# A change to a kernel

A Trainium2 kernel in Tile. Each change is traced through the code before it is run; then its result is given, and at the end why.

## The inputs

From the reference program:

~~~python
D_MODEL = 1024
BATCH = 1
SEQ = 1024
DEPTH = 1
ATTN_HEADS = 4
HEAD_DIM = 64
V_HEAD_DIM = 2 * HEAD_DIM
ATTN_WIDTH = ATTN_HEADS * V_HEAD_DIM
QK_WIDTH = ATTN_HEADS * 2 * HEAD_DIM
ROT_DIM = HEAD_DIM // 4
ROPE_THETA = 500000.0
Q_BLOCK = 128
LAMBDA_INIT_SCALE = 0.1
SSM_WIDTH = D_MODEL // 2
SSM_GROUP = 16
SSM_GROUPS = SSM_WIDTH // SSM_GROUP
SSM_STATE = 64
DT_MIN = 1e-3
DT_MAX = 1e-1
EPS = 1e-6
IN_SIZES = (QK_WIDTH, QK_WIDTH, ATTN_WIDTH, ATTN_WIDTH, SSM_WIDTH, SSM_WIDTH, D_MODEL, D_MODEL)
IN_WIDTH = sum(IN_SIZES)
IN_OFFSETS = tuple(int(o) for o in np.cumsum(IN_SIZES)[:-1])
kernel_name = "hybrid_diffattn_s5_encoder_block"
~~~

The reference program's inputs, by name, type and shape:

~~~text
x: float32 [1, 1024, 1024]
c: float32 [1, 1024]
positions: int32 [1, 1024]
w_ada: float32 [1, 1024, 3072]
b_ada: float32 [1, 3072]
g_pre: float32 [1, 1024]
w_in: float32 [1, 1024, 5120]
lam_qk: float32 [1, 4, 64]
g_subln: float32 [1, 128]
ssm_lam_re: float32 [1, 2, 32, 64]
ssm_lam_im: float32 [1, 2, 32, 64]
ssm_log_dt: float32 [1, 2, 32]
ssm_b_re: float32 [1, 2, 32, 64, 16]
ssm_b_im: float32 [1, 2, 32, 64, 16]
ssm_c_re: float32 [1, 2, 32, 16, 64]
ssm_c_im: float32 [1, 2, 32, 16, 64]
ssm_d: float32 [1, 512]
w_glu: float32 [1, 512, 512]
b_glu: float32 [1, 512]
w_up_attn: float32 [1, 512, 1024]
w_up_ssm: float32 [1, 512, 1024]
w_out: float32 [1, 1024, 1024]
g_final: float32 [1024]
~~~

## The kernel

This version passes the check below. Parts that the changes do not touch are left out, as marked.

~~~python
import math
from collections import deque
from contextlib import ExitStack
import concourse.bass as bass
import concourse.tile as tile
from concourse import mybir
from concourse._compat import with_exitstack
F32 = mybir.dt.float32
F32R = mybir.dt.float32r
I32 = mybir.dt.int32
AF = mybir.ActivationFunctionType
ALU = mybir.AluOpType
AX = mybir.AxisListType
PSUM = bass.MemoryType.PSUM
DRAM = bass.MemoryType.DRAM
P = 128
D = 1024
S = 1024
KD = D // P
T = 8
# ... lines 21 to 30 left out
START = (
    "q0 i q1 a0 q2 v0 s0 q3 s1 t00 a1 g0 q4 t01 e00V g1 v1 t10 e01A t11 g2 q5 s2 s3 w4 t20 a2 e10A v2 t21 "
    "e11A t30 s4 q6 t31 s5 t40 e20A e31V e21A t41 c0 p0 q7 c0 c0 c0 a3 t50 c0 d4 e30A v3 k0 e40A t51 e41A "
    "s6 p1 e50A x0 e51A c1 c1 h00 c1 t60 H0 c1 d5 t61 e60V k1 H1 s7 m0000 x1 e61A t70 L0 W3 h10 t71 X "
# ... lines 35 to 62 left out
):
    nc = tc.nc
    V, A, G, PE, SP = nc.vector, nc.scalar, nc.gpsimd, nc.tensor, nc.sync
    def tt(o, a, b, op, e=None):
        (e or V).tensor_tensor(out=o, in0=a, in1=b, op=op)
    def mul(o, a, b, e=None):
        tt(o, a, b, ALU.mult, e)
    def add(o, a, b, e=None):
# ... lines 71 to 73 left out
    def ts(o, a, s1, s2, op0, op1=None, e=None):
        if op1 is None:
# ... lines 76 to 78 left out
    def stt(o, a, s, b, op0, op1):
        V.scalar_tensor_tensor(out=o, in0=a, scalar=s, in1=b, op0=op0, op1=op1)
    def act(o, i, f, **kw):
        A.activation(out=o, in_=i, func=f, **kw)
    def f32(ap):
        return ap.bitcast(F32)
    def split(hi, lo, src, lo_eng=None):
        act(hi, src, AF.Copy)
        sub(lo, src, f32(hi), lo_eng)
    pp = ctx.enter_context(tc.tile_pool(name="pp", bufs=1, side="left"))
    ps_mm = ctx.enter_context(tc.tile_pool(name="ps_mm", bufs=2, space=PSUM, side="left"))
    dr = ctx.enter_context(tc.tile_pool(name="dr", bufs=1, space=DRAM))
    cst = pp.tile([P, C_W], F32, name="cst")
    ident = cst[:, C_ID:C_ID + P]
    ones = pp.tile([P, 1], F32, name="ones")
    cols = pp.tile([P, 48], F32, name="cols")
    lamc = pp.tile([P, 1], F32, name="lamc")
    silc = pp.tile([P, KD], F32, name="silc")
    CC, CG, CB, CBG, CSUB = 0, 8, 16, 40, 44
# ... lines 98 to 103 left out
    ofd = dr.tile([4, P, S], F32, name="ofd")
    gad = dr.tile([8, P, S], F32, name="gad")
    zad = dr.tile([4, P, S], F32, name="zad")
# ... lines 107 to 114 left out
    for b in range(4):
        plan.append((w0, OU + b * P, 8))
    for b in range(4):
        plan.append((w0, OZS + b * P, 8))
    for b in range(4):
        plan.append((w0, OZA + b * P, 8))
    for m in range(8):
        plan.append((w0, OGS + m * P, 8))
    for m in range(GA1):
        plan.append((w0, OGA + m * P, 8))
    for n in range(2):
        plan.append((w_glu[0], n * 2 * P, 4))
    for m in range(4):
        plan.append((w_up_ssm[0], m * 2 * P, 4))
    for o in (OQ, OK, OV):
        plan.append((w0, o, 8))
    for h in range(1, 4):
        for o in (OQ, OK, OV):
            plan.append((w0, o + h * P, 8))
    for m in range(GA1, 8):
        plan.append((w0, OGA + m * P, 8))
    for m in range(4):
        plan.append((w_up_attn[0], m * 2 * P, 4))
    w_state = {"load": 0, "split": 0, "get": 0, "eng": V}
    w_raw, w_hl = {}, {}
    def w_load(t=None):
# ... lines 141 to 145 left out
        if t is None:
            t = pp.tile([P, 8 * P], F32, tag="wr", bufs=2, name="wr")
        SP.dma_start(out=t[:].rearrange("p (k n) -> p k n", k=k), in_=src[:, c0:c0 + n].rearrange("(k p) n -> p k n", p=P))
        w_raw[i] = t
        w_state["load"] += 1
    def w_split():
        i = w_state["split"]
# ... lines 153 to 155 left out
        h = pp.tile([P, 8 * P], F32R, tag="wh", bufs=2, name="wh")
        l = pp.tile([P, 8 * P], F32R, tag="wl", bufs=2, name="wl")
        split(h, l, r, w_state["eng"])
        k = plan[i][2]
        w_hl[i] = tuple(t[:].rearrange("p (k n) -> p k n", k=k) for t in (h, l))
        w_state["split"] += 1
    def w_get(c0=None):
        i = w_state["get"]
        assert c0 is None or plan[i][1] == c0, (i, plan[i][1], c0)
        while w_state["load"] <= i:
            w_load()
        while w_state["split"] <= i:
# ... lines 168 to 170 left out
    def w_ahead():
        i = w_state["get"]
        while w_state["split"] <= min(i, len(plan) - 1):
            while w_state["load"] <= w_state["split"]:
# ... lines 175 to 180 left out
        for hf in range(2):
# ... lines 182 to 196 left out
    def run_all(g):
        for _ in g:
            pass
    def drive(main, fill):
        budget = 0.0
        for q in main:
            budget += q or 0.1
            while budget > 0:
                w = next(fill, None)
                if w is None:
# ... lines 207 to 212 left out
    def rr_merge(*gs):
        gs = list(gs)
        while gs:
            for g in list(gs):
                if next(g, gs) is gs:
# ... lines 218 to 220 left out
    def rsqrt_gen(pool, ss, n, scale, tg, res):
# ... lines 222 to 225 left out
        res.append(y)
        ts(v, ss, scale, EPS, ALU.mult, ALU.add)
# ... lines 228 to 232 left out
        for _ in range(3):
            mul(t, y, y)
            yield
            stt(t, t, -0.5, v, ALU.mult, ALU.mult)
            yield
            stt(y, t, 1.5, y, ALU.add, ALU.mult)
            yield
    def exp_precise(pool, dst, src, n, tg="ex"):
# ... lines 241 to 251 left out
        stt(r, k, -LN2HI, xc, ALU.mult, ALU.add)
        yield
        stt(r, k, -LN2LO, r, ALU.mult, ALU.add)
# ... lines 255 to 258 left out
        for n, q in enumerate((720, 120, 24, 6, 2, 1)):
            stt(p, p, 1.0 / q, r, ALU.add, ALU.mult)
# ... lines 261 to 269 left out
    def sincos(pool, s, co, th, n):
# ... lines 271 to 274 left out
        for sh in (16, 6, 0):
# ... lines 276 to 280 left out
            for pc in (p1, p2, p3):
                stt(r, k, -pc, src, ALU.mult, ALU.add)
# ... lines 283 to 293 left out
        for q1, q2 in ((-5040, -40320), (120, 720), (-6, -24)):
            stt(s, s, 1.0 / q1, w, ALU.add, ALU.mult)
            stt(co, co, 1.0 / q2, w, ALU.add, ALU.mult)
            yield
        stt(s, s, 1.0, r, ALU.add, ALU.mult)
        stt(co, co, 0.5, w, ALU.add, ALU.mult)
        yield
        for _ in range(2):
            ts(k, co, -1.0, 1.0, ALU.mult, ALU.add)
            stt(co, s, 2.0, s, ALU.mult, ALU.mult)
            yield
            stt(s, s, 2.0, k, ALU.mult, ALU.mult)
# ... lines 306 to 315 left out
    def limit(g, n):
        for _ in range(n):
            if next(g, g) is g:
                return
            yield
    def bc(ap, axis, shape):
        return ap.unsqueeze(axis).to_broadcast(shape)
    def startup():
# ... lines 324 to 326 left out
        xq = tc.alloc_tile_pool(name="xq", bufs=1, side="right")
# ... lines 328 to 342 left out
        def load_x(t):
            xt.append(xq.tile([P, D], F32, tag="x", bufs=T, name="x"))
            SP.dma_start(out=xt[t], in_=xv[t])
        def load_wa(k):
# ... lines 347 to 349 left out
            for a in range(2):
                SP.dma_start(out=w[:, :, a], in_=wav[:, :, a * D + k * P:a * D + k * P + P])
        SP.dma_start(out=cst, in_=cst_in)
# ... lines 353 to 359 left out
        A.dma_start(out=rows[CSUB:CSUB + 1, :], in_=g_subln)
# ... lines 361 to 373 left out
        for q in range(4):
            G.dma_start(out=dd[32 * q:32 * q + 32], in_=dv[q].partition_broadcast(32))
        G.dma_start(out=lq, in_=lam_qk[0].partition_broadcast(P))
# ... lines 377 to 389 left out
            V.tensor_copy(out=pr, in_=pr_.pop("ps")[:, 0:96].rearrange("p (a g) -> p a g", a=3))
# ... lines 391 to 411 left out
        def csq(o_r, o_i, i_r, i_i, t):
            mul(t, i_i, i_i)
            mul(o_r, i_r, i_r)
            stt(o_i, i_r, 2.0, i_i, ALU.mult, ALU.mult)
# ... lines 416 to 430 left out
        def seed(tab, m):
            G.memset(tab[:, 0, 0], 1.0)
            G.memset(tab[:, 1, 0], 0.0)
# ... lines 434 to 437 left out
        def params_b():
            mag, sn, co, lr, li, den = (small[k] for k in ("mag", "sn", "co", "lr", "li", "den"))
            are, aim = sb("are"), sb("aim")
# ... lines 441 to 473 left out
            def e_pow():
                cur = (co, sn)
                t0 = sb("et0")
                for q in range(8):
# ... lines 478 to 480 left out
                    if q >= 2:
                        es.append(nxt)
                    if q == 1:
                        half.append(nxt)
# ... lines 485 to 491 left out
            for _ in rr_merge(coef(), w_tab(), e_pow(), r8_gen()):
# ... lines 493 to 516 left out
            for _ in rr_merge(r_tab(tb), h_tab(tc_), f_gen()):
# ... lines 518 to 520 left out
            mul(dd, dd, bc(cst[:, C_EYE:C_EYE + 16], 1, [P, 8, 16]), G)
            yield
        def put_tabs():
# ... lines 524 to 526 left out
            act(wt[0:64], small["wn"][0:64], AF.Copy)
            act(wt[64:P], small["wn"][64:P, :, ::-1, :], AF.Copy)
            yield 4.0
            for dst, nm in ((rb, "rbn"), (ra, "ran")):
                src = small[nm]
                act(dst[:, 0], src[:, 0], AF.Copy)
                act(dst[0:64, 1], src[0:64, 1], AF.Copy)
                act(dst[64:P, 1], src[64:P, 1], AF.Copy, scale=-1.0)
                yield 0.1
            tabs.update(wt=wt, rb=rb, ra=ra)
        def lam_gen():
# ... lines 538 to 543 left out
            V.tensor_reduce(out=ls, in_=lp, axis=AX.X, op=ALU.add)
# ... lines 545 to 552 left out
        def params_c():
            s2 = s2p[0]
            bn = [s2.tile([32, 2, 1024], F32, tag="bn", bufs=2, name="bn") for _ in range(2)]
            cn = [s2.tile([P, 4, 2, 64], F32, tag="cn", bufs=2, name="cn") for _ in range(2)]
            for i, (bsrc, csrc) in enumerate(((b_re, c_re), (b_im, c_im))):
                SP.dma_start(out=bn[i], in_=bsrc[0].rearrange("d g p h -> g d (p h)"))
                for d in range(2):
                    SP.dma_start(out=cn[i][:, :, d, :], in_=csrc[0, d].rearrange("(t g) h p -> (g h) t p", t=4))
# ... lines 561 to 563 left out
            G.memset(bz, 0.0)
            yield 4.0
            for i in range(2):
# ... lines 567 to 570 left out
                act(bs[:, i], ps[:].rearrange("p (h g) -> p h g", h=16), AF.Copy)
# ... lines 572 to 575 left out
                act(bc_[:, i, :, :, 1], ps[:].rearrange("p (g h) -> p g h", h=16), AF.Copy)
# ... lines 577 to 579 left out
        def params_d():
# ... lines 581 to 591 left out
            for i in range(2):
                for d in range(2):
                    act(bz[64 * d:64 * d + 64, i, :, d, :], bb[64 * d:64 * d + 64, i].rearrange("p h g -> p g h"), AF.Copy,
                        scale=1.0 - 2.0 * i)
# ... lines 596 to 600 left out
        def acc(k):
# ... lines 602 to 607 left out
            else:
                stt(a, w[:, kk], silc[:, kk:kk + 1], a, ALU.mult, ALU.add)
# ... lines 610 to 620 left out
        def h_sc(k):
            ps = hps.pop(k)
            sc = st.tile([P, 2], F32, tag="sc", bufs=3, name="sc")
            b = cols[:, CB + k:CB + k + 9:8]
# ... lines 625 to 629 left out
            ts(sc[:, 1:2], ps[:, 3:4], b[:, 1:2], cols[:, CG + k:CG + k + 1], ALU.add, ALU.mult)
# ... lines 631 to 633 left out
        ss = xq.tile([P, 8], F32, name="ss")
        def sq(t):
            act(junk, xt[t], AF.Square, accum_out=ss[:, t:t + 1])
# ... lines 637 to 639 left out
        def rs_act(sl):
            act(rs[:, sl], ss[:, sl], AF.Sqrt, scale=1.0 / D, bias=eps[:, 0:1])
        def rs_vec(sl):
            y, v, t = rs[:, sl], rv[:, sl], rt[:, sl]
            ts(v, ss[:, sl], 1.0 / D, EPS, ALU.mult, ALU.add)
# ... lines 645 to 648 left out
            stt(t, t, -0.5, v, ALU.mult, ALU.mult)
            yield
            stt(y, t, 1.5, y, ALU.add, ALU.mult)
# ... lines 652 to 654 left out
        def scale(t):
            ts(xt[t], xt[t], rs[:, t:t + 1], None, ALU.mult)
        def turn(t, k4):
# ... lines 658 to 665 left out
        def ev(t, k4, e):
            o, i = xnT[:, k4 * 4:k4 * 4 + 4, t * P:t * P + P], pss.pop((t, k4))[:].rearrange("p (k j) -> p k j", k=4)
            if e is V:
                V.tensor_copy(out=o, in_=i)
            else:
                act(o, i, AF.Copy)
        def w_tile(i, part):
            if i == 2:
                return st.tile([P, 8 * P], F32R, tag="w2" + part, bufs=1, name="w2" + part)
            return pp.tile([P, 8 * P], F32R, tag="w" + part, bufs=2, name="w" + part)
        def w_hi(i):
            wu[i] = [w_tile(i, "h")]
            act(wu[i][0], w_raw[i], AF.Copy)
        def w_lo(i):
            wu[i].append(w_tile(i, "l"))
            sub(wu[i][1], w_raw.pop(i), f32(wu[i][0]))
            if i < 3:
                w_state["split"] = w_state["get"] = max(i + 1, w_state["get"])
            else:
                w_hl[i] = tuple(t[:].rearrange("p (k n) -> p k n", k=8) for t in wu[i])
                w_state["split"] = i + 1
        hid = {}
        def h_hi(k, hf):
# ... lines 689 to 692 left out
            act(hid["hh"][:, k, sl], xnT[:, k, sl], AF.Identity, scale=s[:, 1:2], bias=s[:, 0:1])
# ... lines 694 to 697 left out
        def h_full(k):
            s = hsc.pop(k)
            act(xnT[:, k, :], xnT[:, k, :], AF.Identity, scale=s[:, 1:2], bias=s[:, 0:1])
        def h_lo(k):
            sub(hid["hl"][:, k, :], xnT[:, k, :], f32(hid["hh"][:, k, :]))
        def warm(n):
            ps = last["tp"]
            for _ in range(n):
# ... lines 706 to 716 left out
        ps = tp()
        PE.transpose(ps[:, 0:45], rows, ident[0:45, 0:45])
        V.tensor_copy(out=cols[:, 0:45], in_=ps[:, 0:45])
        sgc = pq.tile([P, KD], F32, name="sgc")
        ts(sgc, cols[:, CC:CC + 8], -1.0, None, ALU.mult)
        ts(cols[:, CB + 8:CB + 16], cols[:, CB + 8:CB + 16], 1.0, None, ALU.add)
        ts(cols[:, CSUB:CSUB + 1], cols[:, CSUB:CSUB + 1], 1.0 - LAM_INIT, None, ALU.mult)
        def silu_c():
            run_all(exp_precise(pq, sgc, sgc, KD, "sx"))
            ts(sgc, sgc, 1.0, None, ALU.add)
            V.reciprocal(out=sgc, in_=sgc)
            mul(silc, cols[:, CC:CC + 8], sgc)
        RG = [slice(0, 2), slice(2, 4), slice(4, 6), slice(6, 8)]
        ENG = {"V": V, "A": A}
        steps = {
            "q": sq, "i": silu_c, "a": lambda g: rs_act(RG[g]), "v": lambda g: run_all(rs_vec(RG[g])), "s": scale, "t": turn,
            "e": lambda t, k4, e: ev(t, k4, ENG[e]), "H": w_hi, "L": w_lo, "p": h_pe, "c": acc, "k": h_k, "x": h_sc, "h": h_hi,
            "f": h_full, "l": h_lo, "m": mm, "w": warm, "d": load_wa, "X": x_done, "W": lambda i: w_load(),
# ... lines 735 to 737 left out
        for s in START.split():
# ... lines 739 to 743 left out
        def u_evac(b):
            t = pp.tile([P, S], F32, tag="stg", bufs=2, name="uT")
            def f(hf, sl, ps):
                tv = t[:].rearrange("p (t j) -> p t j", t=T)[:, 4 - 4 * hf:8 - 4 * hf]
                act(tv[:, ::-1], ps[:].rearrange("p (t j) -> p t j", t=4), AF.Copy)
                if hf == 1:
                    SP.dma_start(out=ud[b * P:b * P + P, :], in_=t)
# ... lines 751 to 756 left out
        def rest():
            w_state["eng"] = V
            sp2.append(tc.alloc_tile_pool(name="sp2", bufs=1, side="right"))
            s2p.append(tc.alloc_tile_pool(name="s2", bufs=1, side="right"))
            pc = params_c()
            yield next(pc)
# ... lines 763 to 768 left out
    def side_angles(rq):
        pi = rq.tile([P, T], I32, name="pi")
        pf = rq.tile([P, T], F32, name="pf")
        SP.dma_start(out=pi, in_=positions[0].rearrange("(j t) -> j t", t=T))
        yield
        V.tensor_copy(out=pf, in_=pi)
        yield
        an = rq.tile([P, T, 8], F32, name="an")
        mul(an, bc(pf[:], 2, [P, T, 8]), bc(cst[:, C_FREQ:C_FREQ + 8], 1, [P, T, 8]))
        sn = rq.tile([P, T * 8], F32, name="sn")
        co = rq.tile([P, T * 8], F32, name="co")
        yield from sincos(rq, sn, co, an[:].rearrange("p t f -> p (t f)"), T * 8)
        rt.update(co=co, sn=sn)
    def ssm_main(t, ye):
        yo = tc.alloc_tile_pool(name="yo", bufs=1, side="right")
        hb = tc.alloc_tile_pool(name="hb", bufs=1, side="right")
        psw = tc.alloc_tile_pool(name="ps_ssm", bufs=1, space=PSUM, side="right")
        wt, rb, ra, bct, bz, dd, r8 = (t[k] for k in ("wt", "rb", "ra", "bc", "bz", "dd", "r8"))
        st_ = {}
        def outer(o_r, o_i, br, bi, wr, wi, tmp):
            mul(o_r, br, wr)
            mul(tmp, bi, wi)
            sub(o_r, o_r, tmp)
            mul(o_i, bi, wr)
            mul(tmp, br, wi)
            add(o_i, o_i, tmp)
        def stage_a(i):
            g = slice(4 * i, 4 * i + 4)
            cb = hb.tile([P, 2, 4, 8, 16, 2], F32, tag="cb", bufs=3, name="cb")
            tv = hb.tile([P, 4, 8, 32], F32, tag="t1", bufs=1, name="tv")
            sc = [P, 4, 8, 32]
            bv = [bc(bct[:, q, g].rearrange("p g h x -> p g (h x)"), 2, sc) for q in range(2)]
            wv = [bc(wt[:, q, :, g].rearrange("p k g -> p g k"), 3, sc) for q in range(2)]
            cf = cb[:].rearrange("p q g t h x -> p q g t (h x)")
            outer(cf[:, 0], cf[:, 1], bv[0], bv[1], wv[0], wv[1], tv)
            st_[i] = dict(cb=cb)
        def stage_rot(i):
            g = slice(4 * i, 4 * i + 4)
            rr = hb.tile([P, 2, 4, 8, 16], F32, tag="rr", bufs=2, name="rr")
            tv = hb.tile([P, 4, 8, 32], F32, tag="t1", bufs=1, name="tv")
            sr = [P, 4, 4, 16]
            rv = [bc(ra[:, q, :, g].rearrange("p k g -> p g k"), 3, sr) for q in range(2)]
            rw = [bc(rb[:, q, :, g].rearrange("p k g -> p g k"), 2, sr) for q in range(2)]
            outer(rr[:, 0, :, 4:8], rr[:, 1, :, 4:8], rv[0], rv[1], rw[0], rw[1], tv[:, :, 0:4, 0:16])
            st_[i]["rr"] = rr
        def stage_r(i):
            d = st_[i]
            rr = d["rr"]
            rt = hb.tile([P, 4, P], F32, tag="rt", bufs=2, name="rt")
            act(rt, bc(r8[:, 4 * i:4 * i + 4], 2, [P, 4, P]), AF.Copy)
            G.memset(rt[0:64, :, 0:1], 0.0)
            G.memset(rt[64:P, :, P - 1:P], 0.0)
            for q in range(2):
                f = rr[:, q].rearrange("p g a b -> p g (a b)")
                act(f[:, :, 0:64][:, :, ::-1], f[:, :, 64:P], AF.Copy, scale=1.0 - 2.0 * q)
            d["rt"] = rt
        def stage_u(i):
            ut = hb.tile([P, 4, P], F32, tag="ut", bufs=2, name="ut")
            for q in range(4):
                r0 = (4 * i + q) * 16
                SP.dma_start(out=ut[:, q, :], in_=ud[r0:r0 + 16, :].rearrange("h (t j) -> t h j", t=T))
            st_[i]["ut"] = ut
        def stage_b(i):
            d = st_[i]
            cb = d["cb"]
            gt = hb.tile([P, 2, 4, P], F32, tag="gt", bufs=1, name="gt")
            for q in range(2):
                ps = psw.tile([P, 512], F32, tag="tp", bufs=2, name="tp")
                for c4 in range(4):
                    PE.transpose(ps[:, c4 * P:c4 * P + P], cb[:, q, c4, :, :, 0].rearrange("p t h -> p (t h)"), ident)
                act(gt[:, q], ps[:].rearrange("p (c q) -> p c q", c=4), AF.Copy)
            d.update(gt=gt)
        def stage_k(i):
            d = st_[i]
            cb = d["cb"]
            kp = psw.tile([P, P], F32, tag="k", bufs=1, name="kp")
            for c4 in range(4):
                for q in range(2):
                    PE.matmul(out=kp[32 * c4:32 * c4 + 32, :],
                              lhsT=bz[:, q, 4 * i + c4].rearrange("p d h -> p (d h)"),
# ... lines 849 to 856 stand in the diff
            m = hb.tile([P, 4, P], F32, tag="m", bufs=2, name="m")
            for c4 in range(4):
                src = kd[i, 32 * c4:32 * c4 + 16, :]
                SP.dma_start(out=m[:, c4, :], in_=toeplitz(src))
            d.update(m=m)
        def toeplitz(src):
            a = src.unsqueeze(0).to_broadcast([8, 16, 240])
            ap = [list(q) for q in a.ap]
            ap[0] = [16, 8]
            ap[2] = [1, P]
            return bass.AP(tensor=src.tensor, offset=src.offset, ap=ap)
        def stage_c(i):
            d = st_[i]
            gt, ut, rr = d["gt"], d["ut"], d["rr"]
            wp = [psw.tile([P, 4, P], F32, tag="w", bufs=2, name="w") for _ in range(2)]
            for q in range(2):
                for c4 in range(4):
                    PE.matmul(out=wp[q][:, c4, :], lhsT=gt[:, q, c4, :], rhs=ut[:, c4, :], start=True, stop=True)
            rre = rr[:, 0].rearrange("p g a b -> p g (a b)")
            rim = rr[:, 1].rearrange("p g a b -> p g (a b)")
            wv = hb.tile([P, 2, 4, P], F32, tag="wv", bufs=1, name="wv")
            t1 = hb.tile([P, 4, P], F32, tag="t1", bufs=1, name="t1")
            mul(wv[:, 0], wp[0], rre)
            mul(t1, wp[1], rim)
            add(wv[:, 0], wv[:, 0], t1)
            mul(wv[:, 1], wp[0], rim)
            mul(t1, wp[1], rre)
            sub(wv[:, 1], wv[:, 1], t1)
            d.update(wv=wv, rre=rre, rim=rim)
        def stage_s(i):
            d = st_[i]
            wv, rt = d["wv"], d["rt"]
            sb = hb.tile([P, 2, 514], F32, tag="sb", bufs=1, name="sb")
            rf = rt[:].rearrange("p g j -> p (g j)")
            for q in range(2):
                wf = wv[:, q].rearrange("p g j -> p (g j)")
                V.tensor_tensor_scan(out=sb[0:64, q, 2:514], data0=rf[0:64], data1=wf[0:64],
                                     initial=0.0, op0=ALU.mult, op1=ALU.add)
                V.tensor_tensor_scan(out=sb[64:P, q, 0:512][:, ::-1], data0=rf[64:P, ::-1], data1=wf[64:P, ::-1],
                                     initial=0.0, op0=ALU.mult, op1=ALU.add)
            sv = sb[:, :, 1:513].rearrange("p q (g j) -> p q g j", g=4)
            V.memset(sv[0:64, :, :, 0:1], 0.0)
            V.memset(sv[64:P, :, :, P - 1:P], 0.0)
            d.update(sv=sv)
        def stage_d(i):
            d = st_.pop(i)
            sv, rre, rim = (d[k] for k in ("sv", "rre", "rim"))
            z = hb.tile([P, 2, 4, P], F32, tag="z", bufs=1, name="z")
            t1 = hb.tile([P, 4, P], F32, tag="t1", bufs=1, name="t1")
            mul(z[:, 0], sv[:, 0], rre)
            mul(t1, sv[:, 1], rim)
            add(z[:, 0], z[:, 0], t1)
            mul(z[:, 1], sv[:, 1], rre)
            mul(t1, sv[:, 0], rim)
            sub(z[:, 1], z[:, 1], t1)
            return d, z
        def stage_e(i, d, z):
            ut, cb, m = d["ut"], d["cb"], d["m"]
            yp = psw.tile([P, 4, P], F32, tag="y", bufs=1, name="yp")
            for c4 in range(4):
                PE.matmul(out=yp[:, c4, :], lhsT=m[:, c4, :], rhs=ut[:, c4, :], start=True, stop=False)
                for q in range(2):
                    PE.matmul(out=yp[:, c4, :], lhsT=cb[:, q, c4, :, :, 1].rearrange("p t h -> p (t h)"),
                              rhs=z[:, q, c4, :], start=False, stop=(q == 1))
            ys = yo.tile([P, 4, P], F32, tag="ys", bufs=2, name="ys")
            act(ys, yp, AF.Copy if i < NH - 1 else AF.Gelu_apprx_tanh)
            for c4 in range(4):
                r0 = (4 * i + c4) * 16
                SP.dma_start(out=yd[r0:r0 + 16, :].rearrange("h (t j) -> t h j", t=T), in_=ys[:, c4, :])
        NH = 8
        w_state["eng"] = V
        ang = side_angles(yep)
        next(ang)
        stage_a(0)
        stage_rot(0)
        stage_u(0)
        yield 8.0
        stage_r(0)
        stage_b(0)
        stage_a(1)
# ... lines 937 to 943 left out
        for i in range(NH):
# ... lines 945 to 958 left out
            if prev is not None:
                stage_e(*prev)
            if i in (3, 5, 7):
                SP.dma_start(out=ye[:, (i - 3) // 2], in_=yd[(i - 3) // 2 * P:(i - 1) // 2 * P, :])
# ... lines 963 to 967 left out
        w_state["eng"] = G
        run_all(ang)
# ... lines 970 to 976 left out
    def side_evac(dst, m, func):
        t = pp.tile([P, S], F32, tag="stg", bufs=2, name="side")
        scale = 0.5 if func == AF.Tanh else 1.0
        def f(hf, sl, ps):
            act(t[:, sl], ps, func, scale=scale)
            if hf == 1:
                SP.dma_start(out=dst[m], in_=t)
# ... lines 984 to 988 left out
    s1_fill = chain(unit(OU + 3 * P, 8, hh, hl, u_evac(3)), lazy_units([(OZS + b * P, zsd, b, AF.Silu) for b in range(4)]
                         + [(OZA + b * P, zad, b, AF.Silu) for b in range(4)]
# ... lines 991 to 999 left out
    def side_prep(rq, ps2):
        xs = rq.tile([P, 2, T, 2, 64], F32, name="xs")
        G.memset(xs[:, 0], 1.0)
        G.memset(xs[:, 1], 0.0)
        wg = {}
        def load_wg(kk):
            if kk < KD:
                wg[kk] = rq.tile([P, D], F32, tag="wg", bufs=4, name="wg")
                SP.dma_start(out=wg[kk], in_=w_ada[0, kk * P:kk * P + P, 2 * D:3 * D])
        bg = rq.tile([1, D], F32, name="bg")
        SP.dma_start(out=bg, in_=b_ada[0, 2 * D:3 * D].unsqueeze(0))
# ... lines 1011 to 1032 left out
        for kk in range(KD):
# ... lines 1034 to 1036 left out
            else:
                stt(acc, w, silc[:, kk:kk + 1], acc, ALU.mult, ALU.add)
            load_wg(kk + 4)
            for _ in range(SB):
                yield
        add(acc[0:1, :], acc[0:1, :], bg)
        for _ in range(SC):
            yield
        gr = rq.tile([1, D], F32, name="gr")
        for hf in range(2):
            ps = ps2.tile([1, 512], F32, tag="tp", bufs=2, name="gp")
            PE.matmul(out=ps, lhsT=ones, rhs=acc[:, hf * 512:hf * 512 + 512], start=True, stop=True)
            act(gr[:, hf * 512:hf * 512 + 512], ps, AF.Copy, scale=0.5)
            yield
        SP.dma_start(out=gd, in_=gr)
    SB, SC = 4, 4
    def s2_main():
# ... lines 1054 to 1058 left out
        def load_g(m):
            if m < 8:
                gts[m] = yp.tile([P, S], F32, tag="gt", bufs=3, name="gt")
                SP.dma_start(out=gts[m], in_=gsd[m])
        yq = tc.alloc_tile_pool(name="yq", bufs=1, side="right")
# ... lines 1064 to 1066 left out
        def load_z(n):
            if n < 4:
                zts[n] = yq.tile([P, S], F32, tag="zt", bufs=2, name="zt")
                SP.dma_start(out=zts[n], in_=zsd[n])
                mul(zts[n], zts[n], ye[:, n] if n < 3 else t, G)
        co = yp.tile([P, T * 8], F32, name="cos")
        sn = yp.tile([P, T * 8], F32, name="sin")
        G.tensor_copy(out=co, in_=rt["co"])
        G.tensor_copy(out=sn, in_=rt["sn"])
        rt.update(co=co, sn=sn)
        t = yq.tile([P, S], F32, name="yt")
        for r in range(2):
            SP.dma_start(out=t[64 * r:64 * r + 64], in_=yd[3 * P + 64 * r:3 * P + 64 * r + 64, :])
# ... lines 1080 to 1084 left out
        for b in range(3):
            split(yh[:, b], yl[:, b], ye[:, b])
            yield 1.5
        act(t[0:64], t[0:64], AF.Gelu_apprx_tanh)
        split(yh[:, 3], yl[:, 3], t)
        w_state["eng"] = V
        yield 1000.0
        def glu_ev(n):
            def ev(hf, sl, ps):
                zt = zts[n]
                sg = yq.tile([P, 512], F32, tag="sg", bufs=2, name="sg")
                act(sg, ps, AF.Sigmoid, bias=cols[:, CBG + n:CBG + n + 1])
                mul(sg, sg, zt[:, sl])
                split(y2h[:, n, sl], y2l[:, n, sl], sg)
# ... lines 1099 to 1113 left out
        def up_ev(m):
            def ev(hf, sl, ps):
                gt = gts[m]
                if hf == 0:
                    pts[m] = yg.tile([P, S], F32, tag="pt", bufs=2, name="pt")
                stt(pts[m][:, sl], gt[:, sl], 1.0, ps, ALU.add, ALU.mult)
# ... lines 1120 to 1123 left out
        w_state["eng"] = G
        for m in range(0, 8, 2):
            for q in unit_pair(m * P, y2h, y2l, [up_ev(m), up_ev(m + 1)]):
                next(prep, None)
                yield q
        run_all(prep)
# ... lines 1130 to 1134 left out
    po = tc.alloc_tile_pool(name="po", bufs=1, side="right")
    p3 = tc.alloc_tile_pool(name="p3", bufs=1, side="right")
    ps3 = tc.alloc_tile_pool(name="ps_3", bufs=1, space=PSUM, side="right")
    heads = {}
# ... lines 1139 to 1143 left out
        while pend:
            pop()
    def skip():
        pass
    def with_pend(g, every):
        for n, q in enumerate(g):
            if q is not None and n % every == 0:
                pop()
            yield q
    def rope_unit(c0, scale, h, finish):
        t = {}
        def ev(hf, sl, ps):
            if hf == 0:
                t["q"] = p3.tile([P, S], F32R, tag="ta", bufs=2, name="rq")
            tq = t["q"]
            lo = tq
            q = f32(tq[:, sl])
            e = V if h == 0 else G
            act(q, ps, AF.Copy, scale=scale)
            def turn():
                sh = p3.tile([P, 512], F32, tag="tb", name="rs")
                V.stream_shuffle(out=sh, in_=q, mask=ROPE_SWAP)
                mul(sh, sh, sinT[:, sl], e)
                mul(q, q, cosT[:, sl], e)
                add(q, q, sh, e)
            def cut():
                if hf == 0:
                    t["h"] = p3.tile([P, S], F32R, tag="tc", name="rh")
                hi = t["h"]
                act(hi[:, sl], q, AF.Copy)
                sub(lo[:, sl], q, f32(hi[:, sl]), e)
            pend.extend([turn, skip, skip, cut])
            if hf == 1:
                pend.append(lambda: finish(t["h"], lo))
        yield from unit(c0, 8, hh, hl, ev)
    def prep_q(h):
        qq = p3.tile([P, 2, S], F32R, tag="qq", bufs=2, name="qq")
        heads.setdefault(h, {})["qq"] = qq
        def finish(hi, lo):
            SP.dma_start(out=f32(qq[0:64, 0]), in_=f32(hi[0:64]))
            SP.dma_start(out=f32(qq[64:P, 0]), in_=f32(lo[0:64]))
            SP.dma_start(out=f32(qq[0:64, 1]), in_=f32(hi[64:P]))
            SP.dma_start(out=f32(qq[64:P, 1]), in_=f32(lo[64:P]))
            heads[h]["q_done"] = True
            if h == 0:
                turn_q(0)
        yield from rope_unit(OQ + h * P, 0.125, h, finish)
    def prep_k(h):
        kk = p3.tile([P, 2, S], F32R, tag="kk", bufs=2, name="kk")
        heads[h].update(kk=kk)
        def finish(hi, lo):
            for cc in range(2):
                for r, t in enumerate((hi, lo)):
                    SP.dma_start(out=f32(kk[64 * r:64 * r + 64, cc]), in_=f32(t[64 * cc:64 * cc + 64]))
        yield from rope_unit(OK + h * P, 1.0, h, finish)
    qb_t = {}
    def turn_q(p):
        h, q = divmod(p, 4)
        if h > 3:
            return
        qq = heads[h]["qq"]
        assert heads[h].get("q_done")
        qb_t[p] = qb = p3.tile([P, 2, 256], F32R, tag="qb", bufs=2, name="qb")
        tok = slice(q * 256, q * 256 + 256)
        for r in range(2):
            SP.dma_start(out=f32(qb[64 * r:64 * r + 64]), in_=f32(qq[64 - 64 * r:P - 64 * r, :, tok]))
    def prep_v(h):
        vt = p3.tile([P, S], F32, tag="tv", name="vt")
        heads[h]["vt"] = vt
        def ev(hf, sl, ps):
            act(vt[:, sl], ps, AF.Copy)
        yield from unit(OV + h * P, 8, hh, hl, ev)
    def make_v(h):
        vt = heads[h].pop("vt")
        vh = p3.tile([P, 8, P], F32R, tag="vh", name="vh")
        vl = p3.tile([P, 8, P], F32R, tag="vl", name="vl")
        for hf in range(2):
            ps = ps3.tile([P, 4, P], F32, tag="tp", bufs=2, name="tp")
            for k in range(4):
                PE.transpose(ps[:, k, :], vt[:, (hf * 4 + k) * P:(hf * 4 + k + 1) * P], ident)
            split(vh[:, hf * 4:hf * 4 + 4], vl[:, hf * 4:hf * 4 + 4], ps)
        heads[h].update(vh=vh, vl=vl)
    def load_za(h):
        heads[h]["sz"] = po.tile([P, S], F32, tag="sz", name="sz")
        SP.dma_start(out=heads[h]["sz"], in_=zad[h])
    def s3_fill():
        for h in range(1, 4):
            yield from prep_q(h)
            yield from prep_k(h)
            yield from prep_v(h)
        yield from lazy_units([(OGA + m * P, gad, m, AF.Tanh) for m in range(GA1, 8)])
    e_t, wt_t = {}, {}
    def qk(g):
        h, i = divmod(g, 8)
        H = heads[h]
        if i == 0:
            flush()
            H["zr"] = po.tile([P, 8, 2], F32, tag="zr", bufs=2, name="zr")
        tok = slice(i * P, i * P + P)
        tb = slice(i % 2 * P, i % 2 * P + P)
        nm = p3.tile([P, 2], F32, tag="nm", bufs=2, name="nm")
        zz = p3.tile([P, 2], F32, tag="zz", bufs=2, name="zz")
        es = []
        for cc in range(2):
            sc = ps3.tile([P, S], F32, tag="sc", bufs=2, name="sc")
            for hf in range(2):
                sl = slice(hf * 512, hf * 512 + 512)
                PE.matmul(out=sc[:, sl], lhsT=H["qq"][:, cc, tok], rhs=H["kk"][:, cc, sl], start=True, stop=False)
                PE.matmul(out=sc[:, sl], lhsT=qb_t[g // 2][:, cc, tb], rhs=H["kk"][:, cc, sl], start=False, stop=True)
            V.tensor_reduce(out=nm[:, cc:cc + 1], in_=sc, axis=AX.X, op=ALU.max, negate=True)
            e = p3.tile([P, S], F32, tag="e", bufs=4, name="e")
            act(e, sc, AF.Exp, bias=nm[:, cc:cc + 1], accum_out=zz[:, cc:cc + 1])
            es.append(e)
        e_t[g] = (es, zz)
        if g % 2 == 0:
            turn_q(g // 2 + 1)
    def mix(g):
        h, i = divmod(g, 8)
        es, zz = e_t[g]
        r = heads[h]["zr"][:, i]
        w = p3.tile([P, 1], F32, tag="wm", bufs=2, name="wm")
        V.reciprocal(out=r, in_=zz)
        stt(w, r[:, 1:2], zz[:, 0:1], lamc, ALU.mult, ALU.mult)
        stt(es[0], es[1], w[:, 0:1], es[0], ALU.mult, ALU.add)
        e_t[g] = es[0]
    def transpose_w(g):
        p, s = divmod(g, 2)
        if s == 0:
            wt_t[p] = (p3.tile([P, 8, 256], F32R, tag="wth", name="wth"),
                       p3.tile([P, 8, 256], F32R, tag="wtl", name="wtl"))
        wh, wl = wt_t[p]
        e = e_t.pop(g)
        for hf in range(2):
            ps = ps3.tile([P, 4, P], F32, tag="tp", bufs=2, name="tp")
            for k in range(4):
                kt = hf * 4 + k
                PE.transpose(ps[:, k, :], e[:, kt * P:kt * P + P], ident)
            split(wh[:, hf * 4:hf * 4 + 4, s * P:s * P + P], wl[:, hf * 4:hf * 4 + 4, s * P:s * P + P], ps)
    def pv(p):
        h, q = divmod(p, 4)
        H = heads[h]
        wh, wl = wt_t.pop(p)
        ps = ps_mm.tile([P, 512], F32, tag="mm", name="pv")
        n = 0
        for kt in range(8):
            for a, r in ((H["vh"], wh), (H["vh"], wl), (H["vl"], wh)):
                PE.matmul(out=ps[:, 0:256], lhsT=a[:, kt, :], rhs=r[:, kt, :], start=(n == 0), stop=(n == 23))
                n += 1
        if q == 0:
            H["o"] = po.tile([P, S], F32, tag="o", name="o")
        act(H["o"][:, q * 256:q * 256 + 256], ps[:, 0:256], AF.Copy)
    def o_turn(h):
        H = heads[h]
        o = H["o"]
        H["on"] = on = pp.tile([P, 8, P], F32, tag="stg", bufs=2, name="on")
        for hf in range(2):
            ps = ps3.tile([P, 4, P], F32, tag="tp", bufs=2, name="tp")
            for k in range(4):
                PE.transpose(ps[:, k, :], o[:, (hf * 4 + k) * P:(hf * 4 + k + 1) * P], ident)
            act(on[:, hf * 4:hf * 4 + 4], ps, AF.Copy)
    def o_norm(h, e=G):
# ... lines 1305 to 1313 stand in the diff
            yield
        rs = res[0]
        mul(rs, rs, zr[:, :, 0])
        yield
        mul(on, on, bc(rs[:], 2, [P, 8, P]), e)
    def o_back(h):
        H = heads.pop(h)
        on, sz = H["on"], H["sz"]
        pss = []
        for hf in range(2):
            ps = ps3.tile([P, 512], F32, tag="tp", bufs=2, name="tp")
            for k in range(4):
                PE.transpose(ps[:, k * P:k * P + P], on[:, hf * 4 + k, :], ident)
            pss.append(ps)
        of = pp.tile([P, S], F32, tag="stg", bufs=2, name="of")
        for hf, ps in enumerate(pss):
            sl = slice(hf * 512, hf * 512 + 512)
            stt(of[:, sl], ps, cols[:, CSUB:CSUB + 1], sz[:, sl], ALU.mult, ALU.mult)
        return of
    def s3_main():
        run_all(with_pend(chain(prep_q(0), prep_k(0), prep_v(0)), 1))
        flush()
        make_v(0)
        NG = 32
        gens = {}
        def spot(s, g):
            h, i = divmod(g, 8)
            if g < 8:
                return
            if (i, s) == EV["v"] and h < 4:
                make_v(h)
            if (i, s) == EV["turn"]:
                o_turn(h - 1)
                load_za(h - 1)
            if (i, s) == EV["sq"]:
                gens[h] = o_norm(h - 1)
                next(gens[h])
            if (i, s) == EV["norm"]:
                run_all(gens[h])
            if (i, s) == EV["back"]:
                of = o_back(h - 1)
                SP.dma_start(out=ofd[h - 1], in_=of)
        for g in range(NG + 2):
            fa, fb = (FA, FB) if g < 24 else (LA, LB)
            if g < NG:
                qk(g)
            if 1 <= g <= NG:
                mix(g - 1)
            spot(0, g)
            yield fa
            spot(1, g)
            if g >= 3 and g % 2 == 1:
                pv((g - 3) // 2)
            if 1 <= g <= NG:
                transpose_w(g - 1)
            spot(2, g)
            yield fb / 2
            spot(3, g)
            yield fb / 2
    FA, FB = 3.1, 1.0
    LA, LB = 2.45, 1.0
    EV = {"v": (1, 3), "turn": (2, 3), "sq": (3, 3), "norm": (4, 0), "back": (5, 3)}
    fill3 = with_pend(s3_fill(), 2)
    drive(s3_main(), fill3)
    p3.release()
    p2.release()
    op = tc.alloc_tile_pool(name="op", bufs=1, side="right")
    oh = op.tile([P, 4, S], F32R, name="oh")
    ol = op.tile([P, 4, S], F32R, name="ol")
    sgs, pts = {}, {}
    def load_m(m):
        if m < 8:
            sgs[m] = op.tile([P, S], F32, tag="sg", bufs=3, name="sga")
            SP.dma_start(out=sgs[m], in_=gad[m])
# ... lines 1388 to 1403 stand in the diff
    drive(s3_tail(), fill3)
    ps3.release()
    hpq[1].release()
    hpq[0].release()
    mp = tc.alloc_tile_pool(name="mp", bufs=1, side="left")
    ps4 = tc.alloc_tile_pool(name="ps_4", bufs=1, space=PSUM, side="right")
    mh = mp.tile([P, 8, S], F32R, name="mh")
    ml = mp.tile([P, 8, S], F32R, name="ml")
    wq = tc.alloc_tile_pool(name="wq", bufs=1, side="left")
    class Pool4:
        @staticmethod
        def tile(*a, **k):
            k["tag"] = "m4"
            return ps4.tile(*a, bufs=6, **k)
    wv = w_out[0].rearrange("(k p) n -> p k n", p=P)
    ov = out[0].rearrange("(j t) d -> t j d", t=T)
    xv = x[0].rearrange("(j t) d -> t j d", t=T)
    wo = []
    def load_wo(hf, pool):
        woh = pool.tile([P, 8, 512], F32R, name="woh")
        wol = pool.tile([P, 8, 512], F32R, name="wol")
        wo.append((woh, wol))
        raws = {}
        def load(j):
            if j < 4:
                raws[j] = wq.tile([P, 8 * P], F32, tag="wor", bufs=2, name="wor")
                SP.dma_start(out=raws[j][:].rearrange("p (k n) -> p k n", k=2),
                             in_=wv[:, 2 * j:2 * j + 2, hf * 512:hf * 512 + 512])
        load(0)
        load(1)
        for j in range(4):
            yield
            split(woh[:, 2 * j:2 * j + 2].rearrange("p k n -> p (k n)"),
                  wol[:, 2 * j:2 * j + 2].rearrange("p k n -> p (k n)"), raws[j])
            load(j + 2)
    wgen = load_wo(0, wq)
    late = []
    def merge_late():
        if late:
            m, sl = late.pop(0)
            split(mh[:, m, sl], ml[:, m, sl], pts[m][:, sl])
            if sl.start > 0:
                load_m(m + 3)
    def merge_ev(m):
        def ev(hf, sl, ps):
            sg, pt = sgs[m], pts[m]
            stt(sg[:, sl], sg[:, sl], 1.0, ps, ALU.add, ALU.mult)
            add(pt[:, sl], pt[:, sl], sg[:, sl], G if m < 7 else V)
            merge_late()
            late.append((m, sl))
        return ev
    for m in range(3):
        load_m(m)
    w_state["eng"] = V
    for m in range(0, 8, 2):
        for n, _ in enumerate(unit_pair(m * P, oh, ol, [merge_ev(m), merge_ev(m + 1)], Pool4)):
            if m == 0 and n == 12 or m in (2, 4) and n in (2, 10):
                next(wgen, None)
    merge_late()
    run_all(wgen)
    op.release()
    po.release()
    fp = tc.alloc_tile_pool(name="fp", bufs=1, side="right")
    xr = []
    for t in range(T):
        a = fp.tile([P, D], F32, tag="xr", bufs=T, name="xr")
        SP.dma_start(out=a, in_=xv[t])
        xr.append(a)
        if t == 0:
            gate = pp.tile([P, D], F32, tag="wh", bufs=2, name="gate")
            SP.dma_start(out=gate, in_=gd[0].partition_broadcast(P))
            wgen = load_wo(1, fp)
            next(wgen)
    gf = pp.tile([P, D], F32, tag="wl", bufs=2, name="gf")
    SP.dma_start(out=gf, in_=g_final.partition_broadcast(P))
    sq = fp.tile([P, T, 3], F32, name="sq")
    cc = fp.tile([P, T], F32, name="cc")
    xg = pp.tile([P, D], F32, tag="wh", bufs=2, name="xg")
    def part(t, sl, ps, j, mid=None):
        x_t = xr[t][:, sl]
# ... lines 1484 to 1489 left out
        jk = pp.tile([P, D], F32, tag="stg", bufs=2, name="jk")
        act(jk[:, 0:n], x_t, AF.Square, accum_out=sq[:, t, j:j + 1])
    def cut(t, hf, lo, n):
        ps = Pool4.tile([P, 512], F32, name="op")
# ... lines 1494 to 1501 left out
    def inv(t, j):
# ... lines 1503 to 1505 left out
        act(y, sq[:, t, j:j + 1], AF.Sqrt, scale=1.0 / D, bias=cc[:, t:t + 1])
        stt(v, sq[:, t, j:j + 1], 1.0 / D, cc[:, t:t + 1], ALU.mult, ALU.add)
        V.reciprocal(out=y, in_=y)
        mul(u, y, y)
        stt(u, u, -0.5, v, ALU.mult, ALU.mult)
        stt(y, u, 1.5, y, ALU.add, ALU.mult)
        return y[:, 0:1]
    def finish(t, rs):
        stt(xr[t], xr[t], rs, gf, ALU.mult, ALU.mult)
        SP.dma_start(out=ov[t], in_=xr[t])
    for t in range(T):
        part(t, slice(0, 512), cut(t, 0, 0, 512), 0)
        next(wgen, None)
        ts(cc[:, t:t + 1], sq[:, t, 0:1], 1.0 / D, EPS, ALU.mult, ALU.add)
# ... lines 1520 to 1525 left out
    mul(xg[:, 0:512], xr[t][:, 0:512], gf[:, 0:512], G)
    part(t, slice(512, 768), cut(t, 1, 0, 256), 1)
    finish(T - 2, rs)
    part(t, slice(768, D), cut(t, 1, 256, 256), 2,
         lambda: stt(cc[:, t:t + 1], sq[:, t, 1:2], 1.0 / D, cc[:, t:t + 1], ALU.mult, ALU.add))
    mul(xg[:, 512:D], xr[t][:, 512:D], gf[:, 512:D], G)
    rs = inv(t, 2)
    act(xg[:, 0:512], xg[:, 0:512], AF.Copy, scale=rs)
    SP.dma_start(out=ov[t][:, 0:512], in_=xg[:, 0:512])
# ... lines 1535 to 1551 left out
def kernel(**inputs):
# ... lines 1553 to 1560 left out
    for name, a in named:
        arrays[f"in_{name}_dram"] = a
        args.append(nc.dram_tensor(f"in_{name}_dram", a.shape, _mybir.dt.from_np(a.dtype), kind="ExternalInput").ap())
    args.append(nc.dram_tensor("out_0_dram", (1, S, D), F32, kind="ExternalOutput").ap())
# ... lines 1565 to 1569 left out
~~~

## The check

Each version is built for the chip and then run in the instruction-level simulator with its race detector on. The run must end, and the outputs must be finite and agree with the reference within bounds. A version can fail by a data race, a semaphore race, a deadlock, NaN or inf, wrong values, a read of memory that it has not written, or a refusal by the build. The simulator fills memory that was never written with NaN and refuses most reads of bytes that still belong to an earlier tile. Tile gives a tile its slot at its first write; tiles of one tag take their slots in the order in which the code first writes them, while other ready work may be reordered; a deadlock over slots is found when the kernel is built.

## Change 1, to the kernel above

~~~diff
--- before.py
+++ after.py
@@ -849,8 +849,8 @@
                               rhs=cb[:, q, c4, :, :, 1].rearrange("p t h -> p (t h)"), start=(q == 0), stop=(q == 1),
                               tile_position=(0, 32 * c4))
             kf = hb.tile([P, 240], F32, tag="kf", bufs=1, name="kf")
+            act(kf[:, P:240], kp[:, 16:P], AF.Copy)
             V.stream_shuffle(out=kf[:, 0:P], in_=kp, mask=SWAP16)
-            act(kf[:, P:240], kp[:, 16:P], AF.Copy)
             add(kf[:, 112:P], kf[:, 112:P], kp[:, 0:16])
             add(kf[:, 112:P], kf[:, 112:P], dd[:, i])
             SP.dma_start(out=kd[i], in_=kf)
@@ -1305,9 +1305,13 @@
         H = heads[h]
         on, zr = H["on"], H["zr"]
         ss = po.tile([P, 8], F32, tag="oss", name="oss")
-        for t in range(8):
-            jk = po.tile([P, P], F32, tag="jk", name="jk")
-            act(jk, on[:, t], AF.Square, scale=zr[:, t, 0:1], accum_out=ss[:, t:t + 1])
+        z2 = po.tile([P, 8], F32, tag="jk", name="z2")
+        act(H["o"], on[:].rearrange("p t e -> p (t e)"), AF.Square)
+        yield
+        mul(z2, zr[:, :, 0], zr[:, :, 0])
+        V.tensor_reduce(out=ss, in_=H["o"][:].rearrange("p (t e) -> p t e", t=8), axis=AX.X, op=ALU.add)
+        yield
+        mul(ss, ss, z2)
         yield
         res = []
         for _ in rsqrt_gen(po, ss, 8, 1.0 / P, "o", res):
@@ -1388,16 +1392,19 @@
             pts[m] = op.tile([P, S], F32, tag="pt", bufs=3, name="pta")
             SP.dma_start(out=pts[m], in_=pad[m])
     def s3_tail():
-        for h in range(3):
-            t = op.tile([P, S], F32, tag="sg", bufs=3, name="ofl")
-            SP.dma_start(out=t, in_=ofd[h])
-            split(oh[:, h], ol[:, h], t)
         o_turn(3)
         load_za(3)
+        ts_ = []
+        for h in range(3):
+            ts_.append(op.tile([P, S], F32, tag="sg", bufs=3, name="ofl"))
+            SP.dma_start(out=ts_[h], in_=ofd[h])
+        norm = o_norm(3, V)
+        next(norm)
         yield 3.0
-        for _ in o_norm(3, V):
-            pass
-        yield 12.0
+        run_all(norm)
+        for h in range(3):
+            split(oh[:, h], ol[:, h], ts_[h])
+            yield 3.0
         of = o_back(3)
         split(oh[:, 3], ol[:, 3], of)
         yield 1000.0
~~~

### Trace

1. The diff in order.
 - Hunk 1, `stage_k`: the ScalarE copy into `kf[:, P:240]` moves ahead of the VectorE shuffle into `kf[:, 0:P]`. Tags `kf` and `k` (PSUM), DRAM `kd`.
 - Hunk 2, `o_norm`: eight Square calls with `accum_out` become one Square of `on` into `H["o"]`, a reduce into `ss`, and a multiply by `z2 = zr²`. Tags `jk` (now [P, 8]), `oss`, `o`, `zr`, `stg`. Two yields are added.
 - Hunk 3, `s3_tail`: `o_turn(3)` and `load_za(3)` come first, then three `ofl` loads, the norm in two pieces, and three splits with yields. Tags `sg`, `stg`, `sz`, buffers `oh`, `ol`.

2. Hunk 1: does any column of `kf` lose its writer? The copy writes 128..239 from `kp[:, 16:128]`, 112 columns on both sides. The shuffle writes 0..127. The adds read 112..127, which the shuffle wrote, plus `kp[:, 0:16]` and `dd`. The two writes are disjoint, so their order does not affect the bytes. The copy is now the first write of the bufs=1 tile, so it is the one that takes the slot, after the former `kd` DMA has released it.

3. Both instructions read `kp`, one PSUM bank, from ScalarE and VectorE. The Trainium skill's PSUM page says that two engines on one bank and quadrant collide even when both read. Tile's bank tracking serializes same-bank pairs of two engines within a tensor, so the swap only reverses which goes first. No collision follows.

4. Hunk 2, arithmetic. The old value per t was the sum over e of `(zr[t]*on[t,e])²`. The new one is `zr[t]²` times the sum over e of `on[t,e]²`. `zr[:, :, 0]` is [P, 8] and was already read that way by `mul(rs, rs, zr[:, :, 0])`. The view `"p (t e) -> p t e", t=8` is [P, 8, 128], and reducing along X gives [P, 8], the shape of `ss`. The max-subtracted exponentials are at most 1, so a row sum is at most 1024 and the unnormalised squares stay far inside fp32. The values agree up to rounding.

5. Operands. `H["o"]` is [P, 1024] fp32 in SBUF, and `on` flattened is [P, 1024]. Square on ScalarE and the fp32 reduce and multiplies on VectorE use SBUF only. Every element of `H["o"]` is written by Square before the reduce reads it; `ss` is written by the reduce and `z2` by its mul before `mul(ss, ss, z2)`. The `jk` tag shrinks from 512 to 32 bytes. Nothing here is illegal or unwritten.

6. Does Square destroy data still needed in `H["o"]`? Its other reader is `o_turn`, whose PE transposes read `o` and produce `on`. Square reads `on`, hence follows the copies that follow those transposes; the write-after-read is tracked too. `o_back` reads `on` and `sz`, not `o`. The scratch use closes for content.

7. Slot of tag `o`, pool `po`, bufs=1. Is the old tile reused after the next one begins? Trip h=1: `pv(3)` runs at g=9, `o_turn(0)` at g=10 spot 3. At g=11, `pv(4)` has q=0, so it creates `H["o"]` of head 1 and its `act(H["o"][:, ...], ps...)` is the first write. Only afterwards, at g=11 spot 3, does `o_norm(0)` issue Square into head 0's `o`, and at g=12 spot 0 its reduce. So in code order head 1's `o` is first written before head 0's `o` has had its last accesses. The same holds at g=19, 20 and 27, 28.

8. Does that close a cycle? Head 1's first write must wait for head 0's release, which waits for Square and the reduce. Square needs `on` of head 0, written at g=10 from `tp` banks. The reduce needs Square and the `oss` slot, whose former user is finished. `z2` needs `zr` of head 0; `zr` has bufs=2, and head 2's is not needed until g=16. None of these reads head 1's `o` or anything made from it. The releases depend on accessors, the whole trace is known before scheduling, and by default other ready work may go ahead of an instruction that lacks its slot. So Square and the reduce can pass the blocked copy on ScalarE.

9. While the copy is blocked, `pv(4)` holds one of two `mm` banks. Does Square or the reduce need an `mm` bank? No. Fill units at g=11 can use the other bank in turn. `pv(5)` at g=13 comes after the norm in code. `stg` is not a hidden link: `on` already holds its slot from g=10, before the blocked copy, and needs no second one. Head 1's `o_turn` is at g=18, far later. The wait costs time but has an exit.

10. Can head 0's Square overwrite head 1's output? The slot is granted to head 1 only after every accessor of head 0's tile, Square and the reduce included. Reads of another tile's bytes are excluded by that same release.

11. Hunk 3. Three `ofl` tiles take the three `sg` slots. `load_m(0..2)` comes after `drive(s3_tail(), fill3)`, so its `sg` tiles are first written after the `ofl` ones, whose last readers are the splits inside `s3_tail`. `ofd[0..2]` were written at g=13, 21, 29, before these loads, and the DRAM dependence is tracked. No slot is wanted ahead of its release.

12. `norm = o_norm(3, V)` with `next(norm)` issues Square into head 3's `o`; no later `o` is created, and `po` is released only after the merge. `run_all(norm)` finishes the scaling of `on` before `o_back(3)`. The list `ts_` holds all three tiles, each h splits its own, and `oh`, `ol` index 3 still follows from `of`.

13. `stg` in the tail: `on` takes one slot and fill tiles use the other. If a fill tile is half written when `of` wants a slot, `o_back` first transposes `on` into two `tp` banks, which frees `on`, and only then writes `of`. The new yields, 3 + 9 instead of 15, move fill work but the final `yield 1000.0` stays. The left-out parts of `unit` and `rsqrt_gen` are not altered.

14. Weighing: hunks 1 and 3 only reorder tracked accesses, and the new formula is equivalent. The riskiest access is Square into head h−1's `o` after `pv` has issued head h's first write to the single slot. It is closed because neither `act(H["o"], on[:]...)` nor the reduce depends on the new tile, so the slot wait has a way out. What remains is the chance that scheduling cannot pass the blocked copy, which would show as a build-time deadlock. The forecast is a pass, with that as the residual risk.

Verdict before the run: it passes the check (chance of passing: 70 in 100).

### Result

The version deadlocked.

~~~text
DeadlockException: Deadlock detected!
Tile o_5003 (needed by I-5004, InstActivation from kernel.py::82) is waiting for a slot of tag 'o' (without tag= or offset=, a tile's tag is its name) of pool 'po' (bufs=1); all of that tag's slots are held by o_4328.
If the tiles on a line above must be live at the same time, raise bufs= for their tag or give some of them another tag.
  line 1572, in kernel: with _tile.TileContext(nc) as tc:
~~~

## Trying a fix

The message says that I-5004, issued through the `act` helper, needs `o_5003` while `o_4328` holds the only slot of tag `o` in `po`. It names no head. The only printed write that starts such a tile is the copy in `pv` at q == 0. For head 1 that is `pv(4)` at g = 11. `act(H["o"], ..., AF.Square)` comes at g = 11, spot 3, and the reduce at g = 12, spot 0. Both use head 0's tile after its successor was begun; g = 19, 20 and 27, 28 repeat this. The new scratch use set it off: formerly `o_turn` at g = 10 was the last user. Step 8 relied on later work passing the blocked copy. A repair must put both accesses before `pv`; moving them needs no second 4 KiB slot.

~~~diff
--- before.py
+++ after.py
@@ -1308,5 +1308,4 @@
         z2 = po.tile([P, 8], F32, tag="jk", name="z2")
         act(H["o"], on[:].rearrange("p t e -> p (t e)"), AF.Square)
-        yield
         mul(z2, zr[:, :, 0], zr[:, :, 0])
         V.tensor_reduce(out=ss, in_=H["o"][:].rearrange("p (t e) -> p t e", t=8), axis=AX.X, op=ALU.add)
@@ -1377,5 +1376,5 @@
     FA, FB = 3.1, 1.0
     LA, LB = 2.45, 1.0
-    EV = {"v": (1, 3), "turn": (2, 3), "sq": (3, 3), "norm": (4, 0), "back": (5, 3)}
+    EV = {"v": (1, 3), "turn": (2, 3), "sq": (3, 0), "norm": (4, 0), "back": (5, 3)}
     fill3 = with_pend(s3_fill(), 2)
     drive(s3_main(), fill3)
~~~

Square and the reduce now come at spot 0 of g = 11, 19 and 27, before `pv` first writes the next `o`, and after `o_turn` at g = 10, 18 and 26. Every accessor of the old tile then precedes the request for its slot. No tile grows and no tag is added. In `s3_tail` no later `o` follows. The remaining risk is a second fault hidden in the reordered tail, which looks small. Chance of passing: 88 in 100.

The patched version passed the check.

The run confirms that the version now builds and passes once Square and the reduce stand before the next head's first write to tag `o`; it was not run on a chip. The patch cures the fault. It gives up the first added yield and the later spot for Square, while the single pass through `H["o"]` stays. It does not show why the earlier order could find no exit, and no run tested hunk 1 or 3 alone. Nor must every repair put both accesses before `pv`, as was said before the run: the message itself also offers more slots or another tag.

## Why change 1 failed

A tile is released only after all its accessors, and a tag with one slot cannot serve its next tile before then. An access to the old tile that stands after the next tile's first write is safe only if it gets ahead of that write. Under `tc.manual_schedule()`, in which this kernel is traced, each engine issues its instructions in the order written, so on one engine the later access cannot do this.

Here both the copy in `pv` and the Square in `o_norm` go through `A.activation`, the copy first. That the Square stayed behind the copy on ScalarE is likely; the message shows no second waiting tile.

Before the change, the transposes of `o_turn` at g=10 were the last use of head 0's `o`, one trip before `pv(4)`. The eight Square calls wrote into `jk` and left tag `o` alone.

On a chip. The build stops while the instructions are being ordered, so no program exists and nothing reaches a chip.

The trace in hindsight. Step 7 found the inverted order correctly. Step 8 then excused it: "So Square and the reduce can pass the blocked copy on ScalarE." It took reordering to be permitted, but the kernel is traced under `tc.manual_schedule()`, which keeps each engine's instructions in the order written.

Steps 9 and 14 lean on the same assumption ("The wait costs time but has an exit"), though step 14 does name it as the residual risk. Step 10 argues that the release prevents overwriting, which holds; the same release is what the copy waits for.

A comparison with the kernel before the change would have shown the lost gap between the last use of `o` and the next `pv`. The patched version restores that order with the slot count unchanged, and it passes.

To carry over. When a change adds a later access to a tile, compare it in code order with the first write of the tile that must take its slot, which with bufs=1 is the next tile of that tag. If that first write comes earlier, do not count on reordering to free the slot.
